# A change to a kernel

A Trainium2 kernel in raw Bass. Each change is traced through the code before it is run; then its result is given, and at the end why.

## The inputs

From the reference program:

~~~python
D_MODEL = 1024
BATCH = 1
SEQ = 256
DEPTH = 1
DEC_BATCH = 8
DEC_SEQ = 16
PAST_LEN = 256
CHUNK = 64
Q_BLOCK = 128
N_MEM = 256
H_MLA = 8
Q_LORA = 256
KV_LORA = 128
NOPE_DIM = 64
ROPE_DIM = 32
V_DIM = 64
ROPE_THETA = 10000.0
MLA_SCALE = (NOPE_DIM + ROPE_DIM) ** -0.5
H_FOX = 8
HD_FOX = 64
FOX_SCALE = HD_FOX ** -0.5
FORGET_BIAS_INIT = 3.0
H_MEM = 4
HD_MEM = 128
MEM_SCALE = HD_MEM ** -0.5
N_BRANCH = 3
N_EXPERTS = 64
TOP_K = 8
N_GROUPS = 8
TOPK_GROUPS = 4
D_EXPERT = 256
D_SHARED = 256
ROUTED_SCALE = 2.5
ALPHA = (2 * DEPTH) ** 0.25
BETA = (8 * DEPTH) ** -0.25
NORM_EPS = 1e-5
NEG_INF = -1e30
IN_WIDTHS = (Q_LORA, KV_LORA, ROPE_DIM, H_FOX * HD_FOX, H_FOX * HD_FOX, H_FOX * HD_FOX, H_FOX,
             H_MEM * HD_MEM, N_BRANCH * D_MODEL)
D_IN = sum(IN_WIDTHS)
kernel_name = "hybrid_mla_fox_memory_moe_stream_step"
~~~

The reference program's inputs, by name, type and shape:

~~~text
x_prompt: float32 [1, 256, 1024]
x_sample: float32 [8, 16, 1024]
mem_prompt: float32 [1, 256, 1024]
cache_mla_latent: float32 [1, 8, 256, 128]
cache_mla_krope: float32 [1, 8, 256, 32]
cache_fox_k: float32 [1, 8, 256, 8, 64]
cache_fox_v: float32 [1, 8, 256, 8, 64]
cache_fox_logf: float32 [1, 8, 256, 8]
cache_mem_k: float32 [1, 8, 256, 4, 128]
cache_mem_v: float32 [1, 8, 256, 4, 128]
ln1_g: float32 [1, 1024]
ln1_b: float32 [1, 1024]
w_in: float32 [1, 1024, 5544]
b_f: float32 [1, 8]
q_norm_g: float32 [1, 256]
w_q_up: float32 [1, 256, 768]
kv_norm_g: float32 [1, 128]
w_kv_up: float32 [1, 128, 1024]
w_mem_k: float32 [1, 1024, 512]
w_mem_v: float32 [1, 1024, 512]
w_br_mla: float32 [1, 512, 1024]
w_br_fox: float32 [1, 512, 1024]
w_br_mem: float32 [1, 512, 1024]
w_out: float32 [1, 1024, 1024]
ln2_g: float32 [1, 1024]
ln2_b: float32 [1, 1024]
w_router: float32 [1, 1024, 64]
router_bias: float32 [1, 64]
w_e_gate: float32 [1, 64, 1024, 256]
w_e_up: float32 [1, 64, 1024, 256]
w_e_down: float32 [1, 64, 256, 1024]
w_s_gate: float32 [1, 1024, 256]
w_s_up: float32 [1, 1024, 256]
w_s_down: float32 [1, 256, 1024]
~~~

## The kernel

This version passes the check below. Parts that the changes do not touch are left out, as marked.

~~~python
from contextlib import ExitStack
import numpy as np
import concourse.bass as bass
from concourse import mybir
F32 = mybir.dt.float32
I32 = mybir.dt.int32
ALU = mybir.AluOpType
ACT = mybir.ActivationFunctionType
AX = mybir.AxisListType.X
P = 128
D = 1024
KD = D // P
SEQ, NB, NQ, PAST, NMEM = 256, 8, 16, 256, 256
TT = 3
T = TT * P
H, HM = 8, 4
QL, KVL, RD, ND = 256, 128, 32, 64
CHUNK = 64
E, TOPK, NG, TG = 64, 8, 8, 4
FE = 256
CAP = 64
PAIRS = E // 2
CHUNK_CAP = 32
MORE = 92
FIXED = PAIRS + 1
LAST = PAIRS + MORE // 4
EARLY = PAIRS // 2 - 2
COLS = E + MORE + 16
ALPHA = 2.0 ** 0.25
EPS = 1e-5
NEG = -1e30
MLA_SCALE = float(96 ** -0.5)
FOX_SCALE = 0.125
MEM_SCALE = float(128 ** -0.5)
OFF = {}
# ... lines 36 to 39 left out
CST = {}
# ... lines 41 to 46 left out
NCST = _c
NMASK = T + H * 256 + NB * P
MR = RD + 8
GATES = 24
MERGE = [(cb, br, m) for cb in range(2) for br in range(3) for m in range(4)]
# ... lines 52 to 63 left out
    def put(name, a):
        o, w = CST[name]
        c[:a.shape[0], o:o + w] = a
# ... lines 67 to 78 left out
    half = RD // 2
    inv = np.float32(10000.0) ** (-np.arange(half, dtype=np.float32) / np.float32(half))
    pos = np.concatenate([np.arange(SEQ), PAST + np.arange(P) % NQ]).astype(np.float32)
# ... lines 82 to 108 left out
def units():
    u = []
    for kind in ("mla", "fox"):
        for two in range(0, H, 2):
            for q in range(2):
                u += [(kind, "p", two, q, P, (q + 1) * P), (kind, "p", two + 1, q, P, (q + 1) * P)]
    for h in range(HM):
        for q in range(2):
            u.append(("mem", "p", h, q, P, NMEM))
    for b in range(NB):
        u += [("mla", "s", b, 0, P, 3 * P), ("fox", "s", b, 0, P, 3 * P), ("mem", "s", b, 0, P, NMEM)]
    return u
def values_at(U, n):
    kind, g, i = U[n][:3]
    return n + 1 if g == "p" and kind != "mem" and i % 2 == 0 else n
def w_units():
    w = []
    def both(name, col, n):
        w.append((name, 0, col, n))
        w.append((name, 4, col, n))
# ... lines 129 to 143 left out
def plan():
    U = units()
# ... lines 146 to 167 left out
    def gate_piece():
        n, k = pieces.pop(0)
        s.append(("P", "g", n) if k == KD - 2 else ("gpiece", n, k))
# ... lines 171 to 191 left out
            s.append(("T", "o", n - 4))
    while pieces:
        gate_piece()
    s += [("V", "b", cb, br, m) for cb, br, m in MERGE]
    for j in range(TT):
        s.append(("V", "out", j, 0))
        if j:
            s.append(("ln1apply", j - 1))
        if j == TT - 1:
            s += [("T", "x1", 0, 0), ("T", "x1", 0, 1)]
        s.append(("V", "out", j, 1))
        if j == TT - 1:
            s += [("T", "x1", 1, 0), ("T", "x1", 1, 1)]
        s.append(("ln1stats", j))
    s += [("ln1apply", TT - 1), ("V", "rt", 0), ("shpiece", 0)]
    s += [("T", "x1", TT - 1, 0), ("T", "x1", TT - 1, 1), ("V", "rt", 1), ("V", "router")]
    s += [("P", "sh", 0), ("shpiece", 1), ("P", "sh", 1), ("shpiece", 2), ("route",), ("V", "pos"), ("P", "sh", 2)]
    s += [("tables",), ("slots", 0), ("shpiece", 3), ("slots", 1), ("P", "sh", 3), ("shact",)]
    for j in range(TT):
        for half in range(2):
            if 2 * j + half < 3:
                s.append(("chunks", 2 * j + half))
            s.append(("V", "shd", j, half))
    return s
def build(nc, a, outs):
    U = units()
    PLAN = plan()
    WU = w_units()
    NW = 4
    pos_in = {}
    count = {"P": 0, "S": 0, "T": 0, "V": 0}
    for st in PLAN:
        if st[0] in count:
            pos_in[st] = count[st[0]]
            count[st[0]] += 1
    def done_at(*st):
        return pos_in[st] + 1
# ... lines 229 to 242 left out
    PROJ_STORES = 12
    first_of = {"lat": 0, "fk": 2, "fv": 4, "fq": 6, "mq": 8, "mk": 10, "mv": 12, "g": 14, "br": 26, "out": 32, "s_gate": 36, "s_up": 37, "s_down": 38}
    with ExitStack() as ctx:
        def region(name, cols):
            return ctx.enter_context(nc.sbuf_tensor(name, [P, cols], F32))
        def sem(name):
            return ctx.enter_context(nc.semaphore(name))
        class Space:
            def __init__(self, reg, cols, at=0):
                self.reg, self.cols, self.at = reg, cols, at
            def take(self, *shape):
                n = int(np.prod(shape))
                v = self.reg[:, self.at:self.at + n]
                self.at += n
                assert self.at <= self.cols, (self.at, self.cols)
                if len(shape) == 2:
                    v = v.rearrange("p (a b) -> p a b", b=shape[1])
                if len(shape) == 3:
                    v = v.rearrange("p (a b c) -> p a b c", b=shape[1], c=shape[2])
                return v
# ... lines 263 to 265 left out
        x_sb = region("x_sb", 3072)[:, :].rearrange("p (j d) -> p j d", j=TT)
        xT = region("xT", 3072)[:, :].rearrange("p (k t) -> p k t", k=KD)
        R_O = region("branch_out", o_cols)
        R_Y = region("merge", y_cols)
        R_W = region("weight_ring", w_cols)
        R_A = region("arena", a_cols)
        R_M = region("small", m_cols)
        idx = ctx.enter_context(nc.sbuf_tensor("idx", [P, 8], I32))
        table = ctx.enter_context(nc.sbuf_tensor("table", [1, 96], I32))
        def cc(name, rows=P):
            o, w = CST[name]
            return cst[0:rows, o:o + w]
# ... lines 278 to 281 left out
        A = Space(R_A, a_cols)
# ... lines 283 to 304 left out
        OE = Space(R_O, o_cols)
        memT = OE.take(KD, 256)
        wukT = OE.take(4, P)
        YE = Space(R_Y, y_cols)
# ... lines 309 to 314 left out
        B = Space(R_A, a_cols, late)
# ... lines 316 to 320 left out
        L = Space(lngb, lngb_cols)
# ... lines 322 to 327 left out
        Y = Space(R_Y, y_cols)
# ... lines 329 to 334 left out
        M = Space(R_M, m_cols)
# ... lines 336 to 343 left out
        rt = M.take(3, 128)
        mark_fr = M.at
        FR = M.take(T)
        FX = M.take(256)
        LH = M.take(256)
# ... lines 349 to 354 left out
        yT = R_Y[:, :].rearrange("p (k t) -> p k t", k=KD)
        N = Space(R_Y, y_cols)
# ... lines 357 to 361 left out
        TGP = R_W[:, 6144:6144 + TT * COLS * 3].rearrange("p (j x) -> p j x", j=TT)
# ... lines 363 to 365 left out
        counts, chunks, first, more_n = (N.take(1) for _ in range(4))
# ... lines 367 to 374 left out
        XO = Space(R_O, o_cols)
# ... lines 376 to 381 left out
        back = [XO.take(T) for _ in range(2)]
        xg = [R_M[:, mark_fr:mark_fr + D], R_W[:, 2 * D:3 * D]]
        yo = [R_W[:, i * D:(i + 1) * D] for i in range(2)]
        tokens = R_W[:, 3 * D:3 * D + T]
        SH = Space(R_O, o_cols, after_onehot)
        sh_sil, sh_up = SH.take(2, T), SH.take(2, T)
# ... lines 388 to 394 left out
        gates_dram = nc.dram_tensor("gates", (GATES, P, T), F32, kind="Internal").ap()
        x1_dram = nc.dram_tensor("x1_rows", (T, D), F32, kind="Internal").ap()
        ps = {r: [ctx.enter_context(nc.psum_tensor(f"ps_{r}{i}", [P, 512], F32)) for i in range(2)] for r in "PSTV"}
        done = {r: sem(f"{r}_done") for r in "PSTV"}
        free = {r: sem(f"{r}_free") for r in "PSTV"}
# ... lines 400 to 446 left out
        hidden_ready = sem("hidden_ready")
# ... lines 448 to 454 left out
        back_ready = sem("back_ready")
# ... lines 456 to 467 left out
        down_done = sem("down_done")
        yo_ready = sem("yo_ready")
        summed = sem("summed")
        added = sem("added")
# ... lines 472 to 479 left out
        pairs_over = sem("pairs_over")
        last_summed = sem("last_summed")
        last_added = sem("last_added")
# ... lines 483 to 489 left out
        }
        def rowblocks(m, k0, nk, c0, n):
            return m[k0 * P:(k0 + nk) * P, c0:c0 + n].rearrange("(k p) n -> p k n", p=P)
        def gate_buffer(n):
            return n if n < 4 else 4 + (n - 4) % KD
        def unit_stage(n):
            return U[n][4], U[n][5] // P
        def if_more(eng):
            eng.wait_ge(flag_ready, 1)
            n = eng.value_load(table[0:1, MORE:MORE + 1], min_val=0, max_val=MORE)
            return eng.If(n > 4)
        def strips(q, quad):
            return [(h * CHUNK_CAP, CHUNK_CAP, h) for h in range(4)] if quad else [(h * CAP, CAP, 2 * q + h) for h in range(2)]
        tiles = [ps["V"][0], ps["V"][1], ps["S"][1]]
        scaled = [R_A[:, j * D:(j + 1) * D] for j in range(TT)]
        squares = R_A[:, 6144:6144 + D]
        row_sum, neg_mean, square_sum = rt[:, 2, 0:6], rt[:, 2, 8:8 + TT], rt[:, 2, 16:16 + TT]
        def ln2_scale(eng, j):
            return eng.scalar_tensor_tensor(scaled[j], x_sb[:, j, :], neg_mean[:, j:j + 1], lngb[:, 0:D], ALU.add, ALU.mult)
        def ln2_shift(eng, j):
            return eng.scalar_tensor_tensor(x_sb[:, j, :], scaled[j], rst[:, j:j + 1], lngb[:, D:2 * D], ALU.mult, ALU.add)
        block = ctx.enter_context(nc.Block())
        def w_load(eng, n):
            name, k0, c0, w = WU[n] if len(WU[n]) == 4 else WU[n] + (0, 0, 0)
            if n >= NW:
                ring = last_use[n - NW][0]
                eng.wait_ge(done[ring], done_at(*last_use[n - NW]))
            s = n % NW
            if n >= first_of["s_gate"]:
                dst, src = ((sh_gate, rowblocks(a["w_s_gate"][0], 0, KD, 0, FE)), (sh_upw, rowblocks(a["w_s_up"][0], 0, KD, 0, FE)),
                            (sh_down, rowblocks(a["w_s_down"][0], 0, 2, 0, D)))[n - first_of["s_gate"]]
                eng.dma_start(dst, src).then_inc(w_loaded[s], 16)
                return
            eng.dma_start(wring[:, s, :, 0:w], rowblocks(d_of[name], k0, 4, c0, w)).then_inc(w_loaded[s], 16)
        @block.sync
        def _(sp):
# ... lines 526 to 576 left out
            for j in range(TT):
                sp.dma_start(x_sb[:, j, :], xs[j]).then_inc(x_loaded[j], 16)
            for n in range(14, 14 + NW):
                w_load(sp, n)
            def wait_unit(kind, b, ring, group="s"):
                n = next(i for i, u in enumerate(U) if u[:3] == (kind, group, b))
                sp.wait_ge(done[ring], done_at("V", "o", n) if ring == "V" else n + 1)
# ... lines 584 to 625 left out
            sp.wait_ge(x1_ready, TT)
            sp.dma_start(x1_dram.rearrange("(j p) d -> p j d", p=P), x_sb).then_inc(x1_stored, 16)
            sp.dma_start(lngb[:, 0:D], a["ln2_g"].to_broadcast([P, D])).then_inc(ln2_loaded, 16)
            sp.dma_start(lngb[:, D:2 * D], a["ln2_b"].to_broadcast([P, D])).then_inc(ln2_loaded, 16)
            sp.wait_ge(done["P"], done_at("P", "sh", 3))
            sp.dma_start(tokens, a["consts"][:, NCST:NCST + T]).then_inc(tokens_loaded, 16)
            with sp.Fori(1, PAIRS // 2) as i:
# ... lines 633 to 640 left out
            for j in range(TT):
                sp.wait_ge(out_ready[j], 1)
                sp.dma_start(ys[j], x_sb[:, j, :]).then_inc(y_out, 16)
            sp.wait_ge(y_out, 16 * TT)
        def store_pair(eng, name, src):
            eng.dma_start(flat_out("p_" + name, 2), src[:, 0:2, :]).then_inc(stored, 16)
            eng.dma_start(flat_out("s_" + name, 1), src[:, 2:3, :]).then_inc(stored, 16)
        def flat_out(name, nj):
            o = outs[name]
            nd = len(o.shape)
            if nd == 4:
                return o.rearrange("o b s c -> (o b s) c").rearrange("(j p) c -> p j c", p=P)
            return o.rearrange("o b s h c -> (o b s) (h c)").rearrange("(j p) c -> p j c", p=P)
        @block.gpsimd
        def _(pool):
            nc.gpsimd.memset(qcat[RD:64], 0.0).then_inc(rows_set, 1)
            nc.gpsimd.memset(kcat[RD:64], 0.0).then_inc(rows_set, 1)
            nc.gpsimd.memset(fqA[64:66], 1.0).then_inc(rows_set, 1)
            nc.gpsimd.memset(fkA[64:66], 1.0).then_inc(rows_set, 1)
            pool.wait_ge(lat_ready, 1)
            store_pair(pool, "mla_latent", latn)
            store_pair(pool, "mla_krope", kr_rot)
            pool.wait_ge(logf_ready, 1)
            store_pair(pool, "fox_logf", lf_new)
            pool.wait_ge(free["P"], done_at("P", "fk", 2))
            store_pair(pool, "fox_k", fk_tok)
            pool.wait_ge(free["P"], done_at("P", "fv", 2))
            store_pair(pool, "fox_v", fv_tok)
            pool.wait_ge(free["P"], done_at("P", "mk", 1))
            pool.dma_start(flat_out("p_mem_k", 2), mk_tok).then_inc(stored, 16)
            pool.wait_ge(free["P"], done_at("P", "mv", 1))
            pool.dma_start(flat_out("p_mem_v", 2), mv_tok).then_inc(stored, 16)
            pool.wait_ge(stored, 16 * PROJ_STORES)
            pool.wait_ge(done["V"], done_at("V", "out", TT - 1, 1))
            nc.gpsimd.memset(TGP, 0.0).then_inc(tgp_cleared, 1)
            pool.wait_ge(tgp_cleared, 1)
            nc.gpsimd.memset(tgp[:, :, :, 2], -1.0).then_inc(tgp_cleared, 1)
            nc.gpsimd.memset(xg[0], 0.0).then_inc(xg_cleared, 1)
            nc.gpsimd.memset(back[1], 0.0).then_inc(back_ready, 1)
            pool.wait_ge(x1_stored, 16)
            pool.wait_ge(xg_cleared, 1)
            def gather(n, q):
                pool.wait_ge(idx_ready, n + 1)
                if not isinstance(n, int) or n >= 2:
                    pool.wait_ge(xg_turned, 2 * n - 2)
                pool.sem_inc(gathers_started, 1)
                pool.indirect_dma_start(xg[q], None, x1_dram, bass.IndirectOffsetOnAxis(ap=idx[:, q:q + 1], axis=0),
                                        bounds_check=T - 1, oob_is_err=False).then_inc(xg_loaded[q], 16)
            gather(0, 0)
            pool.wait_ge(done["P"], done_at("P", "sh", 3))
            nc.gpsimd.memset(yo[1], 0.0).then_inc(yo_ready, 2)
            nc.gpsimd.memset(xg[1], 0.0).then_inc(xg_cleared, 1)
            pool.wait_ge(xg_cleared, 2)
            gather(1, 1)
            gather(2, 0)
            with pool.Fori(0, EARLY) as i:
                for q in range(2):
                    gather(i * 2 + q + 3, 1 - q)
            for n in range(2 * EARLY + 3, FIXED):
                gather(n, n % 2)
            pool.wait_ge(xg_loaded[0], 16 * (FIXED // 2 + 1))
            pool.wait_ge(xg_loaded[1], 16 * (FIXED // 2))
            with if_more(pool):
                for n in range(FIXED, FIXED + 3):
                    gather(n, n % 2)
                with pool.Fori(0, (LAST - FIXED) // 2) as i:
                    for p in range(2):
                        gather(i * 2 + p + FIXED + 3, p)
                pool.wait_ge(xg_loaded[0], 16 * (LAST // 2 + 2))
                pool.wait_ge(xg_loaded[1], 16 * (LAST // 2 + 2))
        @block.tensor
        def _(pe):
            mm = nc.tensor.matmul
            def bank(st):
                n = pos_in[st]
                if n >= 2:
                    pe.wait_ge(free[st[0]], n - 1)
                return ps[st[0]][n % 2]
            def w_wait(n):
                s = n % NW
                per = [0 if WU[m][0] == "lat" else 16 for m in range(n + 1) if m % NW == s]
                pe.wait_ge(w_loaded[s], sum(per))
                return wring[:, s]
            def tr(out, in_, n):
                return nc.tensor.transpose(out, in_, ident[0:n, 0:n])
            def tok_major(st, first, src, j, w):
                out = bank(st)
                for k in range(KD):
                    if k % 4 == 0:
                        slot = w_wait(first + k // 4) if st[1] != "lat" else wring[:, k // 4]
                    if st == ("P", "lat", 0) and k % 2 == 0:
                        pe.wait_ge(lat_loaded[k // 2], 32)
                    last = mm(out[:, 0:w], src[:, k, j * P:(j + 1) * P], slot[:, k % 4, 0:w], start=(k == 0), stop=(k == KD - 1))
                last.then_inc(done["P"], 1)
            def feat_major(st, first, m):
                out = bank(st)
                for k in range(KD):
                    if k % 4 == 0:
                        slot = w_wait(first + k // 4)
                    last = mm(out[:, 0:T], slot[:, k % 4, m * P:(m + 1) * P], xT[:, k, :], start=(k == 0), stop=(k == KD - 1))
                last.then_inc(done["P"], 1)
# ... lines 742 to 775 left out
            def values(n):
# ... lines 777 to 810 left out
                last.then_inc(done["V"], 1)
            def gate_products(n, k0):
                st = ("P", "g", n)
                out = bank(st) if k0 == 0 else ps["P"][pos_in[st] % 2]
                slot = w_wait(first_of["g"] + (n // 4) * 2 + k0 // 4)
                m = n % 4
                for k in (k0, k0 + 1):
                    last = mm(out[:, 0:T], slot[:, k % 4, m * P:(m + 1) * P], xT[:, k, :], start=(k == 0), stop=(k == KD - 1))
                if k0 == KD - 2:
                    last.then_inc(done["P"], 1)
            def slot_tokens(n, par, quad=False):
                w = 12 if quad else 6
                pe.wait_ge(onehot_built, n + 1)
                for j in range(TT):
                    last = mm(ps["S"][0][:, 0:w], onehot[par][:, j].rearrange("p h c -> p (h c)"), pcol[par][:, j, 0:w],
                              start=(j == 0), stop=(j == TT - 1))
                last.then_inc(slots_done, 1)
            def more_chunks(k):
# ... lines 829 to 832 left out
                    last.then_inc(chunks_done, 1)
                elif k == 1:
                    pe.wait_ge(chunks_ready, 1)
                    mm(ps["S"][1][0:E, 0:1], cc("strict")[0:E, 0:E], chunks[0:E, :], start=True, stop=True).then_inc(chunks_done, 1)
                else:
                    pe.wait_ge(begun_ready, 1)
                    mm(ps["S"][1][:, 0:MORE], cc("ones")[0:E, 0:P], shift[0:E, :], start=True, stop=True)
                    mm(ps["S"][1][0:1, P:P + MORE], cc("tok")[0:E, 0:1], is_in[0:E, :], start=True, stop=True)
                    mm(ps["S"][1][0:1, P + MORE:P + MORE + 1], cc("ones")[0:E, 0:1], chunks[0:E, :], start=True, stop=True).then_inc(chunks_done, 1)
            def shared_products(m, first):
                st = ("P", "sh", m)
                out = bank(st) if first else ps["P"][pos_in[st] % 2]
                if first:
                    w_wait(first_of["s_gate"] + m // 2)
                    pe.wait_ge(free["T"], done_at("T", "x1", 1, 1))
                else:
                    pe.wait_ge(free["T"], done_at("T", "x1", 2, 1))
                ts = slice(0, 256) if first else slice(256, T)
                wv = (sh_gate, sh_upw)[m // 2]
                for k in range(KD):
                    last = mm(out[:, ts], wv[:, k, (m % 2) * P:(m % 2 + 1) * P], xT[:, k, ts], start=(k == 0), stop=(k == KD - 1))
                if not first:
                    last.then_inc(done["P"], 1)
            for st in PLAN:
                ring, key = st[0], st[1:]
                if ring == "T":
                    if key[0] == "lat":
                        j = key[1]
                        pe.wait_ge(ident_loaded, 16)
# ... lines 862 to 944 left out
                        two, r0 = h // 2, (h % 2) * 64
                        pe.wait_ge(free["P"], done_at("P", "qn", two))
                        pe.wait_ge(uk_loaded, 16)
                        out = bank(st)
                        mm(out[:, 0:P], wukT[r0:r0 + 64, two, :], qn_up[r0:r0 + 64, two % 2, 0:P], start=True, stop=True).then_inc(done["P"], 1)
                    elif key[0] == "g":
                        gate_products(key[1], KD - 2)
                    elif key[0] == "sh":
                        shared_products(key[1], False)
                elif ring == "shpiece":
                    shared_products(key[0], True)
                elif ring == "gpiece":
                    gate_products(*key)
                elif ring == "S":
                    n = key[0]
                    if n == 0:
                        pe.wait_ge(masks_loaded, 48)
                        pe.wait_ge(kcat_ready, 1)
                        pe.wait_ge(free["P"], done_at("P", "qa", H - 1))
                    scores(n)
# ... lines 965 to 970 left out
                elif ring == "V":
# ... lines 972 to 996 left out
                    elif key[0] == "b":
                        _, cb, br, m = key
                        pe.wait_ge(free["T"], done_at("T", "o", len(U) - 1))
                        slot = w_wait(first_of["br"] + cb * 3 + br)
                        out = bank(st)
                        for k in range(4):
                            last = mm(out[:, 0:T], slot[:, k, m * P:(m + 1) * P], oT[:, br, k, :], start=(k == 0), stop=(k == 3))
                        last.then_inc(done["V"], 1)
                    elif key[0] == "out":
                        _, j, half = key
                        out = bank(st)
                        for k in range(KD):
                            pe.wait_ge(free["V"], done_at("V", "b", k // 4, 2, k % 4))
                            if k % 4 == 0:
                                slot = w_wait(first_of["out"] + half * 2 + k // 4)
                            last = mm(out[:, :], yT[:, k, j * P:(j + 1) * P], slot[:, k % 4, :], start=(k == 0), stop=(k == KD - 1))
                        last.then_inc(done["V"], 1)
                    elif key[0] == "rt":
                        ts = slice(256, T) if key[1] else slice(0, 256)
                        pe.wait_ge(free["T"], done_at("T", "x1", 1 + key[1], 1))
                        pe.wait_ge(router_loaded, 32)
                        out = bank(st)
                        for k in range(KD // 2):
                            for h in range(2):
                                last = mm(out[h * 64:(h + 1) * 64, ts], w_rt[:, h * 4 + k, :], xT[:, h * 4 + k, ts], start=(k == 0), stop=(k == KD // 2 - 1))
                        last.then_inc(done["V"], 1)
                    elif key[0] == "router":
                        out = bank(st)
                        for j in range(TT):
                            pe.wait_ge(free["V"], done_at("V", "rt", j // 2))
                            last = mm(out[:, j * E:(j + 1) * E], rT[:, j * P:(j + 1) * P], cc("stack"), start=True, stop=True)
                        last.then_inc(done["V"], 1)
                    elif key[0] == "pos":
                        pe.wait_ge(mask_ready, 1)
                        out = bank(st)
                        for j in range(TT):
                            for jj in range(j):
                                mm(out[:, j * E:(j + 1) * E], cc("ones")[:, 0:P], mask[:, jj, :], start=(jj == 0), stop=False)
                            last = mm(out[:, j * E:(j + 1) * E], cc("strict"), mask[:, j, :], start=(j == 0), stop=True)
                        last.then_inc(done["V"], 1)
                    elif key[0] == "shd":
                        _, j, half = key
                        pe.wait_ge(hidden_ready, 1)
                        w_wait(first_of["s_down"])
                        out = bank(st)
                        for m in range(2):
                            last = mm(out[:, :], sh_sil[:, m, j * P:(j + 1) * P], sh_down[:, m, half * 512:(half + 1) * 512],
                                      start=(m == 0), stop=(m == 1))
                        last.then_inc(done["V"], 1)
            def turn(n, q, count):
                pe.wait_ge(xg_loaded[q], 16 * count)
                if not isinstance(n, int):
                    pe.wait_ge(xgT_ready, 2 * n)
                xv = xg[q].rearrange("c (d k) -> c k d", k=KD)
                for half in range(2):
                    for k in range(4):
                        last = nc.tensor.transpose(ps["T"][half][:, k * P:(k + 1) * P], xv[:, half * 4 + k, :], ident)
                    last.then_inc(xg_turned, 1)
            def step(n, q, loaded, quad=False, turned=None, listed=False, lists=None):
                pe.wait_ge(xgT_ready, 2 * n + 2)
                for sems, w, bank, finished in ((gate_loaded, ew_gate, ps["P"][0], gate_done), (up_loaded2, ew_up, ps["P"][1], up_done)):
                    for c, at in loaded:
                        pe.wait_ge(sems[c], at)
                    for k in range(KD):
                        for r, wide, h in strips(q, quad):
                            last = mm(bank[r:r + wide, 0:256], xgT[q][:, k, r:r + wide], w[h][:, k, :], start=(k == 0), stop=(k == KD - 1))
                    last.then_inc(finished, 1)
                if turned is not None:
                    turn(n + 1, 1 - q, turned)
                pe.wait_ge(hid_ready, n + 1)
                pe.wait_ge(idx_ready, n + 3 if lists is None else lists)
                for m in range(2):
                    last = nc.tensor.transpose(ps["S"][0][:, m * P:(m + 1) * P], hid.rearrange("c (f m) -> c m f", m=2)[:, m, :], ident)
                last.then_inc(hid_turned, 1)
                pe.wait_ge(yo_ready, 2 * n + 2)
                pe.wait_ge(back_ready, n + 1)
                for k in range(6):
                    if k >= 2:
                        pe.wait_ge(added, 6 * n + 4 + k)
                    mm(tiles[k % 3][:, :], back[1 - q][:, (k // 2) * P:(k // 2 + 1) * P], yo[1 - q][:, (k % 2) * 512:(k % 2 + 1) * 512],
                       start=True, stop=True).then_inc(summed, 1)
                pe.wait_ge(hidT_ready, n + 1)
                if listed:
                    slot_tokens(n + 3, 1 - q, quad or (isinstance(n, int) and n + 3 >= PAIRS))
                for c, at in loaded:
                    pe.wait_ge(down_loaded[c], at)
                for half in range(2):
                    pe.wait_ge(added, 6 * n + 10 + half)
                    for m in range(2):
                        for r, wide, h in strips(q, quad):
                            last = mm(ps["V"][half][r:r + wide, :], hidT[:, m, r:r + wide],
                                      ew_down[h][:, m, half * 512:(half + 1) * 512], start=(m == 0), stop=(m == 1))
                    last.then_inc(down_done, 1)
# ... lines 1090 to 1101 left out
            with if_more(pe):
                for n in range(FIXED, FIXED + 2):
                    slot_tokens(n, n % 2, True)
                turn(FIXED, FIXED % 2, FIXED // 2 + 1)
                slot_tokens(FIXED + 2, FIXED % 2, True)
                with pe.Fori(0, (LAST - FIXED) // 2) as i:
                    for p in range(2):
                        at = 32 * (PAIRS // 2 + 2) + (i * 2 + p) * 32
                        step(i * 2 + p + FIXED, 1 - p, [(0, at), (1, at)], quad=True, turned=i + (FIXED + 1) // 2 + 1, listed=True)
            pe.wait_ge(pairs_over, 2)
            for k in range(6):
                if k >= 3:
                    pe.wait_ge(last_added, k - 2)
                mm(tiles[k % 3][:, :], back[0][:, (k // 2) * P:(k // 2 + 1) * P], yo[0][:, (k % 2) * 512:(k % 2 + 1) * 512],
                   start=True, stop=True).then_inc(last_summed, 1)
        @block.scalar
        def _(act):
            chain = [0]
            def link(ins):
                chain[0] += 1
                ins.then_inc(act_step, 1)
                act.wait_ge(act_step, chain[0])
            gates = {"made": 0, "stored": 0}
            def store_gates():
                n = gates["stored"]
                if n < gates["made"]:
                    act.wait_ge(free["P"], done_at("P", "g", n))
                    act.dma_start(gates_dram[n], estage).then_inc(gates_stored, 16)
                    gates["stored"] += 1
            def load_gate(n):
                cb, br, m = MERGE[n]
                g = (br * 2 + cb) * 4 + m
                act.wait_ge(gates_stored, 16 * (g + 1))
                act.dma_start(egate[gate_buffer(n)], gates_dram[g]).then_inc(gates_loaded[gate_buffer(n)], 16)
# ... lines 1136 to 1138 left out
            for st in PLAN:
# ... lines 1140 to 1228 left out
                elif ring == "ln1stats":
                    j = key[0]
                    act.wait_ge(lnv_ready, j + 1)
                    fn(rst[:, j:j + 1], rt[:, 0, 2 * j + 1:2 * j + 2], ACT.Sqrt, bias=eps).then_inc(rstd1_ready, 1)
                elif st == ("V", "router"):
                    act.wait_ge(z_ready, 1)
                    fn(sel, sc, ACT.Exp, scale=-1.0).then_inc(ez_ready, 1)
            def pair(n, q):
                act.wait_ge(gate_done, n + 1)
                fn(sil, ps["P"][0][:, 0:256], ACT.Silu).then_inc(silu_ready, 1)
                act.wait_ge(back_ready, n + 2)
                for half in range(2):
                    act.wait_ge(down_done, 2 * n + half + 1)
                    fn(yo[q][:, half * 512:(half + 1) * 512], ps["V"][half][:, :], ACT.Copy, scale=now_info[:, q, 1:2])\
                        .then_inc(yo_ready, 1)
            with act.Fori(0, EARLY) as i:
                for q in range(2):
                    pair(i * 2 + q, q)
            for n in range(2 * EARLY, FIXED):
                pair(n, n % 2)
            act.wait_ge(yo_ready, 2 * FIXED + 2)
            with if_more(act):
                with act.Fori(0, (LAST - FIXED) // 2) as i:
                    for p in range(2):
                        pair(i * 2 + p + FIXED, 1 - p)
                act.wait_ge(yo_ready, 2 * LAST + 2)
            act.sem_inc(pairs_over, 1)
            for j in range(TT):
                act.wait_ge(mean_ready, j + 1)
                fn(squares, x_sb[:, j, :], ACT.Square, bias=neg_mean[:, j:j + 1], accum_out=square_sum[:, j:j + 1]).then_inc(square_ready, 1)
                act.wait_ge(square_ready, j + 1)
                fn(rst[:, j:j + 1], square_sum[:, j:j + 1], ACT.Sqrt, bias=eps, scale=1.0 / D).then_inc(rstd1_ready, 1)
        @block.vector
        def _(dve):
            V = nc.vector
            steps = {dve_step: 0, more_step: 0}
            now = [dve_step]
            def link(ins):
                steps[now[0]] += 1
                ins.then_inc(now[0], 1)
                dve.wait_ge(now[0], steps[now[0]])
            def rope(out, src, cos, sin, t):
                a1, a2 = src[..., 0:16], src[..., 16:32]
                link(V.tensor_tensor(t[0], a1, cos, ALU.mult))
                link(V.tensor_tensor(t[1], a2, sin, ALU.mult))
                link(V.tensor_tensor(out[..., 0:16], t[0], t[1], ALU.subtract))
                link(V.tensor_tensor(t[0], a1, sin, ALU.mult))
                link(V.tensor_tensor(t[1], a2, cos, ALU.mult))
                link(V.tensor_tensor(out[..., 16:32], t[0], t[1], ALU.add))
# ... lines 1278 to 1297 left out
            def norm_stats(j):
                st6 = rt[:, 1, 16 * j:16 * j + 12]
                link(V.bn_stats(st6[:, 0:6], x_sb[:, j, 0:512]))
                link(V.bn_stats(st6[:, 6:12], x_sb[:, j, 512:D]))
                V.bn_aggr(rt[:, 0, 2 * j:2 * j + 2], st6).then_inc(lnv_ready, 1)
            def norm_apply(j, base, ready):
                xv = x_sb[:, j, :]
                dve.wait_ge(lnv_ready, base + j + 1)
                link(V.scalar_tensor_tensor(xv, xv, rt[:, 0, 2 * j:2 * j + 1], lngb[:, 0:D], ALU.subtract, ALU.mult))
                dve.wait_ge(rstd1_ready, base + j + 1)
                link(V.reciprocal(rst[:, j:j + 1], rst[:, j:j + 1]))
                V.scalar_tensor_tensor(xv, xv, rst[:, j:j + 1], lngb[:, D:2 * D], ALU.mult, ALU.add).then_inc(ready, 1)
# ... lines 1310 to 1328 left out
                link(V.tensor_tensor(rep, rep, cc("before").unsqueeze(1).to_broadcast([P, TT, E]), ALU.mult))
# ... lines 1330 to 1359 left out
            def tables():
                dve.wait_ge(free["V"], done_at("V", "pos"))
                link(V.tensor_scalar(tgp[:, :, 0:E, 2], rep, -1.0, None, ALU.add))
# ... lines 1363 to 1365 left out
                    link(V.tensor_copy(counts[0:E], ps["S"][1][0:E, 0:1]))
# ... lines 1367 to 1369 left out
                    link(V.tensor_copy(first[0:E], ps["S"][1][0:E, 0:1]))
# ... lines 1371 to 1376 left out
                    V.tensor_copy(table[0:1, 0:MORE + 1], ps["S"][1][0:1, P:P + MORE + 1]).then_inc(flag_ready, 1)
                    link(V.tensor_scalar(offs, ps["S"][1][:, 0:MORE], 4096.0, None, ALU.add))
            def more_columns(lo, hi):
                dve.wait_ge(flag_ready, 1)
                for i in range(lo, hi):
                    e = dve.value_load(table[0:1, i:i + 1], min_val=0, max_val=E - 1)
                    ins = V.tensor_copy(tgp[:, :, E + i:E + i + 1, :].rearrange("p j o c -> p j (o c)"),
                                        tgp[:, :, bass.ds(e, 1), :].rearrange("p j o c -> p j (o c)"))
                link(ins)
                at = tgp[:, :, E + lo:E + hi, 2]
                link(V.tensor_tensor(at, at, offs[:, lo:hi].unsqueeze(1).to_broadcast([P, TT, hi - lo]), ALU.subtract))
            def build_onehot(n, par, quad=False):
                strips_n, wide = (4, CHUNK_CAP) if quad else (2, CAP)
                first_col = E + (n - PAIRS) * 4 if quad else 2 * n
                V.tensor_copy(pcol[par][:, :, 0:3 * strips_n], tgp[:, :, bass.ds(first_col, strips_n), :].rearrange("p j h c -> p j (h c)"))\
                    .then_inc(column_copied, 1)
                dve.wait_ge(column_copied, n + 1)
                iota = cc("iota")[:, 0:wide].unsqueeze(1).to_broadcast([P, strips_n, wide])
                for j in range(TT):
                    pos = pcol[par][:, j, 0:3 * strips_n].rearrange("p (h c) -> p h c", c=3)[:, :, 2:3].to_broadcast([P, strips_n, wide])
                    oh = onehot[par][:, j].rearrange("p h c -> p (h c)").rearrange("p (h c) -> p h c", c=wide)
                    ins = V.tensor_tensor(oh, iota, pos, ALU.is_equal)
                ins.then_inc(onehot_built, 1)
# ... lines 1400 to 1412 left out
            for st in PLAN:
# ... lines 1414 to 1524 left out
                    V.tensor_reduce(mx[0:rows, n:n + 1], ps["S"][n % 2][0:rows, 0:nk * P], AX, ALU.max, negate=True)\
# ... lines 1526 to 1530 left out
                    dve.sem_inc(free["S"], 1)
# ... lines 1532 to 1621 left out
                    if key[0] == 1:
                        build_onehot(2, 0)
                elif ring == "chunks":
                    more_chunks(key[0])
                elif ring == "route":
                    route()
                elif ring == "tables":
                    tables()
                elif ring == "shact":
                    dve.wait_ge(free["P"], done_at("P", "sh", 3))
                    V.tensor_tensor(sh_sil, sh_sil, sh_up, ALU.mult).then_inc(hidden_ready, 1)
            def take_turned(n, par):
                for half in range(2):
                    dve.wait_ge(xg_turned, 2 * n + half + 1)
                    V.tensor_copy(xgT[par][:, half * 4:half * 4 + 4, :], ps["T"][half][:, :].rearrange("p (k c) -> p k c", k=4)).then_inc(xgT_ready, 1)
            def pair(n, q, quad=False, turned=True, listed=True, built=True):
                dve.wait_ge(silu_ready, n + 1)
                dve.wait_ge(up_done, n + 1)
                V.tensor_tensor(hid, sil, ps["P"][1][:, 0:256], ALU.mult).then_inc(hid_ready, 1)
                if turned:
                    take_turned(n + 1, 1 - q)
                dve.wait_ge(hid_turned, n + 1)
                V.tensor_copy(hidT.rearrange("p m c -> p (m c)"), ps["S"][0][:, 0:256]).then_inc(hidT_ready, 1)
                for k in range(6):
                    dve.wait_ge(summed, 6 * n + k + 1)
                    add_tile(k).then_inc(added, 1)
                V.tensor_copy(now_info[:, q, :], info[:, bass.ds(n, 1), :].rearrange("p o c -> p (o c)")).then_inc(now_copied, 1)
                dve.wait_ge(now_copied, n + 1)
                V.tensor_scalar(back[q], tokens, now_info[:, q, 0:1], None, ALU.is_equal).then_inc(back_ready, 1)
                if listed:
                    copy_slots(n + 3, 1 - q, quad or (isinstance(n, int) and n + 3 >= PAIRS))
# ... lines 1653 to 1656 left out
            def add_tile(k):
                xv = x_sb[:, k // 2, (k % 2) * 512:(k % 2 + 1) * 512]
                return V.tensor_tensor(xv, xv, tiles[k % 3][:, :], ALU.add)
# ... lines 1660 to 1667 left out
            for n in range(2 * EARLY, FIXED):
                pair(n, n % 2, quad=n >= PAIRS, turned=n + 1 < FIXED, listed=n + 3 < FIXED, built=n + 4 < FIXED)
            dve.wait_ge(added, 6 * FIXED + 6)
            dve.wait_ge(back_ready, FIXED + 1)
            with if_more(dve):
                now[0] = more_step
# ... lines 1674 to 1679 left out
                copy_slots(FIXED + 2, FIXED % 2, True)
                build_onehot(FIXED + 3, 1 - FIXED % 2, True)
                with dve.Fori(0, (LAST - FIXED) // 2) as i:
                    for p in range(2):
                        pair(i * 2 + p + FIXED, 1 - p, quad=True)
                dve.wait_ge(added, 6 * LAST + 6)
                dve.wait_ge(back_ready, LAST + 1)
                now[0] = dve_step
            dve.sem_inc(pairs_over, 1)
            def take_last(j):
                for k in (2 * j, 2 * j + 1):
                    dve.wait_ge(last_summed, k + 1)
                    xv = x_sb[:, j, (k % 2) * 512:(k % 2 + 1) * 512]
                    V.tensor_tensor_reduce(xv, xv, tiles[k % 3][:, :], 1.0, 0.0, ALU.add, ALU.add, row_sum[:, k:k + 1]).then_inc(last_added, 1)
                dve.wait_ge(last_added, 2 * j + 2)
                V.tensor_scalar(neg_mean[:, j:j + 1], row_sum[:, 2 * j:2 * j + 1], row_sum[:, 2 * j + 1:2 * j + 2], -1.0 / D,
                                ALU.add, ALU.mult).then_inc(mean_ready, 1)
            def inverse(j):
                dve.wait_ge(rstd1_ready, TT + j + 1)
                return V.reciprocal(rst[:, j:j + 1], rst[:, j:j + 1])
            for j in range(TT):
                take_last(j)
            dve.wait_ge(ln2_loaded, 32)
            dve.wait_ge(mean_ready, TT)
            for j in range(TT):
                link(ln2_scale(V, j))
                link(inverse(j))
                ln2_shift(V, j).then_inc(out_ready[j], 1)
_INS = ["x_t", "mem_t", "w_lat", "w_uk_t", "fox_k_t", "mem_k_t", "latent_t", "krope_t", "x_prompt", "x_sample",
        "cache_mla_latent", "cache_fox_v", "cache_fox_logf", "cache_mem_v", "ln1_g", "ln1_b", "w_in", "b_f", "q_norm_g", "w_q_up",
        "kv_norm_g", "w_kv_up", "w_mem_k", "w_mem_v", "w_br_mla", "w_br_fox", "w_br_mem", "w_out", "ln2_g", "ln2_b",
        "w_router", "router_bias", "w_e_gate", "w_e_up", "w_e_down", "w_s_gate", "w_s_up", "w_s_down"]
_OUTS = [("y_prompt", (1, 256, 1024)), ("y_sample", (8, 16, 1024)), ("p_mla_latent", (1, 1, 256, 128)),
# ... lines 1713 to 1716 left out
def kernel(**inputs):
# ... lines 1718 to 1721 left out
    for name, v in list(inputs.items()) + list(layouts(inputs).items()):
# ... lines 1723 to 1726 left out
        a[name] = nc.dram_tensor(name, v.shape, F32, kind="ExternalInput").ap()
    arrays["consts"] = constants()
    a["consts"] = nc.dram_tensor("consts", (P, NCST + T + NMASK), F32, kind="ExternalInput").ap()
    outs = {n: nc.dram_tensor(n, s, F32, kind="ExternalOutput").ap() for n, s in _OUTS}
# ... lines 1731 to 1734 left out
~~~

## The check

Each version is built for the chip and then run in the instruction-level simulator with its race detector on. The run must end, and the outputs must be finite and agree with the reference within bounds. A version can fail by a data race, a semaphore race, a deadlock, NaN or inf, wrong values, a read of memory that it has not written, or a refusal by the build. The simulator fills memory that was never written with NaN and refuses most reads of bytes that still belong to an earlier tile. The race detector takes semaphore waits and drains, with what follows from them, as order. Queue order serves between TensorE's matmuls and transposes, except in the row-tile case below; on another engine it does not order a compute instruction's write after an earlier compute instruction's read, whatever the distance. It also counts as data races, when nothing orders them, two engines on one PSUM bank and 32-partition quadrant, reads included; two matmuls from different row tiles of one tiling mode into one bank and quadrant; and two Pool instructions in which different Q7 cores both read or both write the same 16 partitions, the cores being counted from each operand's start partition. A wait on an engine's compute instruction covers its earlier compute instructions. Most reads of SBUF or PSUM bytes last written under another tensor's name are refused, padding included.

## Change 1, to the kernel above

~~~diff
--- before.py
+++ after.py
@@ -198,15 +198,13 @@
         if j:
             s.append(("ln1apply", j - 1))
         if j == TT - 1:
-            s += [("T", "x1", 0, 0), ("T", "x1", 0, 1)]
+            s += [("T", "x1", 0, 0), ("T", "x1", 0, 1), ("outpiece",), ("T", "x1", 1, 0), ("T", "x1", 1, 1)]
         s.append(("V", "out", j, 1))
-        if j == TT - 1:
-            s += [("T", "x1", 1, 0), ("T", "x1", 1, 1)]
         s.append(("ln1stats", j))
-    s += [("ln1apply", TT - 1), ("V", "rt", 0), ("shpiece", 0)]
-    s += [("T", "x1", TT - 1, 0), ("T", "x1", TT - 1, 1), ("V", "rt", 1), ("V", "router")]
-    s += [("P", "sh", 0), ("shpiece", 1), ("P", "sh", 1), ("shpiece", 2), ("route",), ("V", "pos"), ("P", "sh", 2)]
-    s += [("tables",), ("slots", 0), ("shpiece", 3), ("slots", 1), ("P", "sh", 3), ("shact",)]
+    s += [("ln1apply", TT - 1), ("V", "rt", 0), ("shpiece", 0, 0, KD)]
+    s += [("T", "x1", TT - 1, 0), ("T", "x1", TT - 1, 1), ("shpiece", 1, 0, 3), ("V", "rt", 1), ("V", "router")]
+    s += [("P", "sh", 0), ("shpiece", 1, 3, KD), ("P", "sh", 1), ("shpiece", 2, 0, KD), ("route",), ("V", "pos"), ("P", "sh", 2)]
+    s += [("tables",), ("slots", 0), ("shpiece", 3, 0, KD), ("slots", 1), ("P", "sh", 3), ("shact", 0), ("shact", 1)]
     for j in range(TT):
         for half in range(2):
             if 2 * j + half < 3:
@@ -500,6 +498,7 @@
             return eng.If(n > 4)
         def strips(q, quad):
             return [(h * CHUNK_CAP, CHUNK_CAP, h) for h in range(4)] if quad else [(h * CAP, CAP, 2 * q + h) for h in range(2)]
+        LAST_SUMS = [0, 2, 4, 1, 3, 5]
         tiles = [ps["V"][0], ps["V"][1], ps["S"][1]]
         scaled = [R_A[:, j * D:(j + 1) * D] for j in range(TT)]
         squares = R_A[:, 6144:6144 + D]
@@ -839,9 +838,19 @@
                     mm(ps["S"][1][:, 0:MORE], cc("ones")[0:E, 0:P], shift[0:E, :], start=True, stop=True)
                     mm(ps["S"][1][0:1, P:P + MORE], cc("tok")[0:E, 0:1], is_in[0:E, :], start=True, stop=True)
                     mm(ps["S"][1][0:1, P + MORE:P + MORE + 1], cc("ones")[0:E, 0:1], chunks[0:E, :], start=True, stop=True).then_inc(chunks_done, 1)
-            def shared_products(m, first):
+            def out_products(st, k0, k1):
+                _, _, j, half = st
+                out = bank(st) if k0 == 0 else ps["V"][pos_in[st] % 2]
+                for k in range(k0, k1):
+                    pe.wait_ge(free["V"], done_at("V", "b", k // 4, 2, k % 4))
+                    if k % 4 == 0:
+                        slot = w_wait(first_of["out"] + half * 2 + k // 4)
+                    last = mm(out[:, :], yT[:, k, j * P:(j + 1) * P], slot[:, k % 4, :], start=(k == 0), stop=(k == KD - 1))
+                if k1 == KD:
+                    last.then_inc(done["V"], 1)
+            def shared_products(m, first, k0=0, k1=KD):
                 st = ("P", "sh", m)
-                out = bank(st) if first else ps["P"][pos_in[st] % 2]
+                out = bank(st) if first and k0 == 0 else ps["P"][pos_in[st] % 2]
                 if first:
                     w_wait(first_of["s_gate"] + m // 2)
                     pe.wait_ge(free["T"], done_at("T", "x1", 1, 1))
@@ -849,7 +858,7 @@
                     pe.wait_ge(free["T"], done_at("T", "x1", 2, 1))
                 ts = slice(0, 256) if first else slice(256, T)
                 wv = (sh_gate, sh_upw)[m // 2]
-                for k in range(KD):
+                for k in range(k0, k1):
                     last = mm(out[:, ts], wv[:, k, (m % 2) * P:(m % 2 + 1) * P], xT[:, k, ts], start=(k == 0), stop=(k == KD - 1))
                 if not first:
                     last.then_inc(done["P"], 1)
@@ -951,8 +960,10 @@
                         gate_products(key[1], KD - 2)
                     elif key[0] == "sh":
                         shared_products(key[1], False)
+                elif ring == "outpiece":
+                    out_products(("V", "out", TT - 1, 1), 0, 4)
                 elif ring == "shpiece":
-                    shared_products(key[0], True)
+                    shared_products(key[0], True, *key[1:])
                 elif ring == "gpiece":
                     gate_products(*key)
                 elif ring == "S":
@@ -1003,14 +1014,7 @@
                             last = mm(out[:, 0:T], slot[:, k, m * P:(m + 1) * P], oT[:, br, k, :], start=(k == 0), stop=(k == 3))
                         last.then_inc(done["V"], 1)
                     elif key[0] == "out":
-                        _, j, half = key
-                        out = bank(st)
-                        for k in range(KD):
-                            pe.wait_ge(free["V"], done_at("V", "b", k // 4, 2, k % 4))
-                            if k % 4 == 0:
-                                slot = w_wait(first_of["out"] + half * 2 + k // 4)
-                            last = mm(out[:, :], yT[:, k, j * P:(j + 1) * P], slot[:, k % 4, :], start=(k == 0), stop=(k == KD - 1))
-                        last.then_inc(done["V"], 1)
+                        out_products(st, 4 if key[1:] == (TT - 1, 1) else 0, KD)
                     elif key[0] == "rt":
                         ts = slice(256, T) if key[1] else slice(0, 256)
                         pe.wait_ge(free["T"], done_at("T", "x1", 1 + key[1], 1))
@@ -1036,10 +1040,10 @@
                         last.then_inc(done["V"], 1)
                     elif key[0] == "shd":
                         _, j, half = key
-                        pe.wait_ge(hidden_ready, 1)
                         w_wait(first_of["s_down"])
                         out = bank(st)
                         for m in range(2):
+                            pe.wait_ge(hidden_ready, m + 1)
                             last = mm(out[:, :], sh_sil[:, m, j * P:(j + 1) * P], sh_down[:, m, half * 512:(half + 1) * 512],
                                       start=(m == 0), stop=(m == 1))
                         last.then_inc(done["V"], 1)
@@ -1108,11 +1112,17 @@
                     for p in range(2):
                         at = 32 * (PAIRS // 2 + 2) + (i * 2 + p) * 32
                         step(i * 2 + p + FIXED, 1 - p, [(0, at), (1, at)], quad=True, turned=i + (FIXED + 1) // 2 + 1, listed=True)
-            pe.wait_ge(pairs_over, 2)
-            for k in range(6):
-                if k >= 3:
-                    pe.wait_ge(last_added, k - 2)
-                mm(tiles[k % 3][:, :], back[0][:, (k // 2) * P:(k // 2 + 1) * P], yo[0][:, (k % 2) * 512:(k % 2 + 1) * 512],
+                pe.wait_ge(yo_ready, 2 * LAST + 1)
+                pe.wait_ge(back_ready, LAST + 1)
+                pe.wait_ge(added, 6 * LAST + 6)
+            pe.wait_ge(yo_ready, 2 * FIXED + 1)
+            pe.wait_ge(back_ready, FIXED + 1)
+            pe.wait_ge(added, 6 * FIXED + 6)
+            for n, k in enumerate(LAST_SUMS):
+                if n >= 3:
+                    pe.wait_ge(pairs_over, 2)
+                    pe.wait_ge(last_added, n - 2)
+                mm(tiles[n % 3][:, :], back[0][:, (k // 2) * P:(k // 2 + 1) * P], yo[0][:, (k % 2) * 512:(k % 2 + 1) * 512],
                    start=True, stop=True).then_inc(last_summed, 1)
         @block.scalar
         def _(act):
@@ -1628,8 +1638,9 @@
                 elif ring == "tables":
                     tables()
                 elif ring == "shact":
-                    dve.wait_ge(free["P"], done_at("P", "sh", 3))
-                    V.tensor_tensor(sh_sil, sh_sil, sh_up, ALU.mult).then_inc(hidden_ready, 1)
+                    m = key[0]
+                    dve.wait_ge(free["P"], done_at("P", "sh", 2 + m))
+                    V.tensor_tensor(sh_sil[:, m, :], sh_sil[:, m, :], sh_up[:, m, :], ALU.mult).then_inc(hidden_ready, 1)
             def take_turned(n, par):
                 for half in range(2):
                     dve.wait_ge(xg_turned, 2 * n + half + 1)
@@ -1686,12 +1697,13 @@
                 dve.wait_ge(back_ready, LAST + 1)
                 now[0] = dve_step
             dve.sem_inc(pairs_over, 1)
-            def take_last(j):
-                for k in (2 * j, 2 * j + 1):
-                    dve.wait_ge(last_summed, k + 1)
-                    xv = x_sb[:, j, (k % 2) * 512:(k % 2 + 1) * 512]
-                    V.tensor_tensor_reduce(xv, xv, tiles[k % 3][:, :], 1.0, 0.0, ALU.add, ALU.add, row_sum[:, k:k + 1]).then_inc(last_added, 1)
-                dve.wait_ge(last_added, 2 * j + 2)
+            def take_last(n):
+                k = LAST_SUMS[n]
+                dve.wait_ge(last_summed, n + 1)
+                xv = x_sb[:, k // 2, (k % 2) * 512:(k % 2 + 1) * 512]
+                V.tensor_tensor_reduce(xv, xv, tiles[n % 3][:, :], 1.0, 0.0, ALU.add, ALU.add, row_sum[:, k:k + 1]).then_inc(last_added, 1)
+            def block_mean(j):
+                dve.wait_ge(last_added, TT + j + 1)
                 V.tensor_scalar(neg_mean[:, j:j + 1], row_sum[:, 2 * j:2 * j + 1], row_sum[:, 2 * j + 1:2 * j + 2], -1.0 / D,
                                 ALU.add, ALU.mult).then_inc(mean_ready, 1)
             def inverse(j):
@@ -1699,6 +1711,9 @@
                 return V.reciprocal(rst[:, j:j + 1], rst[:, j:j + 1])
             for j in range(TT):
                 take_last(j)
+            for j in range(TT):
+                take_last(TT + j)
+                block_mean(j)
             dve.wait_ge(ln2_loaded, 32)
             dve.wait_ge(mean_ready, TT)
             for j in range(TT):
~~~

### Trace

1. The hunks, in order.
- `plan()`: both `("T","x1",1,*)` entries move ahead of `("V","out",2,1)`, with a new `("outpiece",)` before them; `shpiece` gains k bounds, piece 1 is cut at k=3, and `shact` becomes two entries.
- A new `LAST_SUMS = [0, 2, 4, 1, 3, 5]`.
- A new `out_products(st, k0, k1)` over a `ps["V"]` bank; `shared_products` gains `k0, k1` over a `ps["P"]` bank.
- Dispatch of `outpiece`, `shpiece` and `out`.
- `shd` waits `hidden_ready` per m.
- TensorE tail: `pairs_over` moves to n >= 3; new waits on `yo_ready`, `back_ready` and `added`; tiles are indexed by n (`ps["V"][0]`, `ps["V"][1]`, `ps["S"][1]`).
- VectorE: `shact` per m; `take_last(n)` in the new order; `block_mean(j)`.

2. The split of `out 2 1`. Does the piece take its bank safely? `bank(st)` waits `free["V"] >= n - 1` with n the ring position of `("V","out",2,1)`, so the use two places before is free. Only rings in `count` are numbered, and `outpiece` is not one, so positions hold. The piece runs k = 0..3 with `start` at k=0. The later call runs k = 4..7, sets `slot` at k=4 and increments `done["V"]` at `k1 == KD`. Between them stand transposes into `ps["T"]`, which are other banks. The Trainium skill (PSUM) says a `first_mm` clears bits in its own bank and written quadrants only, so the open group keeps its partial sum. Closed.

3. Can the earlier `x1 1` transposes block? They follow `ln1apply 1`, which stands before `outpiece` in the plan and rests on `out 1 *` and `ln1stats 1`, both earlier. `out 2 1` is not needed for them. No cycle in the printed lines; the T handling itself is left out.

4. The split of `shpiece 1`. At k = 0..2, `bank(st)` waits `free["P"]` up to the position before `sh 0`, the last gate; `sh 1` uses the other bank from `sh 0`. `("P","sh",0)` then writes columns 256:384 of the other bank. The second piece, `shpiece 1, 3, KD`, has k0=3, so `ps["P"][pos_in[st] % 2]` is the same bank, with no `start`. The sum runs k=0..2, then 3..7. Its waits on `w_wait` and `free["T"]` are repeated in both pieces. The order holds.

5. `shact`. Entry m waits `free["P"] >= done_at("P","sh",2+m)`, then multiplies `sh_sil[:, m, :]` by `sh_up[:, m, :]` in SBUF, `[128, 384]` each, legal on VectorE. `sh 2` with `sh 0` gives m=0; `sh 3` with `sh 1` gives m=1. The evacuating lines are left out, so which engine frees each bank is not settled here. `hidden_ready` goes 1, 2. `shd` at m=0 waits 1 and at m=1 waits 2, before its read of `sh_sil[:, 1]`. As every `shd` reaches m=1, later expert products into `ps["P"]` still come after `free["P"]` for `sh 3`. Closed by `pe.wait_ge(hidden_ready, m + 1)`.

6. Tail counts. `FIXED = 32 + 1 = 33`. `yo_ready` starts at 2 from the Pool memset of `yo[1]`, then gains two per pair. Pair 32 has q=0: its half 0 brings 2 + 64 + 1 = 67, its half 1 brings 68. `back_ready` starts at 1 and reaches 34 after pair 32. For `added`, `step` wants `6 * n + 4 + k`, so six increments precede the pairs; after 33 pairs it is 6 + 198 = 204. The new waits are 67, 34 and 204.

7. Are the operands of the first three sums ready? n=0,1,2 take k=0,2,4, each with `yo[0][:, 0:512]`, half 0. Count 67 covers that write. `back[0]` is covered by 34. The sums at n=3,4,5 read `yo[0][:, 512:1024]` and wait `pairs_over` 2, which ScalarE raises only after `yo_ready` 68. The reads are ordered.

8. Are the destinations free? n=0 writes `tiles[0] = ps["V"][0]`. Its last readers are ScalarE's half-0 copy of pair 32 (count 67) and VectorE's adds (204): covered. n=2 writes `ps["S"][1]`, last read by `add_tile`, covered by 204. n=1 writes `tiles[1] = ps["V"][1]`. ScalarE's pair 32 does `fn(yo[q][:, half * 512:(half + 1) * 512], ps["V"][half][:, :], ACT.Copy, ...)` with half=1, reading `ps["V"][1]` and raising `yo_ready` to 68. TensorE has waited only for 67.

9. Does another wait supply that order? `back_ready` 34 comes before ScalarE's copies, since `act.wait_ge(back_ready, n + 2)` with n=32 wants 34. `added` 204 is VectorE work that does not follow the half-1 copy. `step(32)` waits `yo_ready` only to 66. `pairs_over` is now waited at `n >= 3`, and `last_added` likewise. `if_more(pe)` waits `flag_ready`, which is long past. The fixed-loop lines 1090 to 1101 are partly unseen; nothing printed there raises the wait to 68. If the conditional branch is taken, the same shape returns with `2 * LAST + 1`, again one short of pair LAST-1's half 1.

10. Consequence of 8 and 9. Matmul n=1 overwrites all 128 partitions and 512 columns of `ps["V"][1]` while ScalarE may still be copying the down product out of it. The old `pe.wait_ge(pairs_over, 2)` before the loop ordered this. The Trainium skill (PSUM) names TensorE write against ScalarE read in one bank and quadrant as a collision, whose reader gets wrong data. The 67 was chosen for the half of `yo` that is read, but the bank it writes belongs to the other half.

11. Remaining tail. `take_last(n)` for n=0..2 fills row_sum 0, 2, 4; n=3..5 fills 1, 3, 5. `block_mean(j)` waits `last_added >= 4 + j`, so both columns 2j and 2j+1 are written before it. Tiles reused at n=3,4,5 wait `last_added` 1, 2, 3. `mean_ready` still rises once per j, and ScalarE's `Square` reads `x_sb[:, j, :]` after it. These close.

12. Weighing. The plan splits and the `shact` split hold on the printed lines. The unordered pair is the n=1 tail matmul against ScalarE's half-1 read of `ps["V"][1]`; no schedule orders it through a wait. The forecast is that the race detector reports a data race on that PSUM bank before any output comparison matters.

Verdict before the run: it fails with a data race (chance of passing: 4 in 100).

### Result

The version failed with a data race.

~~~text
PsumBankConflict: PSUM bank conflict (core 0): PE WRITE(ps_V1) and the earlier Activation READ(ps_V1) both use PSUM bank 7, partitions 0-31, and nothing orders them: the earlier instruction is Activation instruction #318 and engine PE is only synchronized with Activation instructions through #317.
Prior Instruction I-6006 : ACT Activation wait:S[down_done]>=66 out=[dt.float32@weight_ring_set+512:[[8192, 128], [1, 512]]] in=[dt.float32@ps_V1_set:[[512, 128], [1, 512]], 0, dt.float32@merge_set+2084:[[3072, 128], [1, 1]], 0] func=ActivationFunctionType.Copy  update:S[yo_ready]++1
Current Instruction I-5399 :  PE Matmult out=[dt.float32@ps_V1_set:[[512, 128], [1, 512]]] in=[dt.float32@weight_ring_set:[[8192, 128], [1, 512]], dt.float32@branch_out_set+3712:[[4608, 128], [1, 128]]] start_tensor_calc=True stop_tensor_calc=True tile_size=(128, 128) tile_position=(0, 0)  update:S[last_summed]++1
~~~

## Trying a fix

Step 8 found this: the PE WRITE(ps_V1) is tail sum n=1, and Activation #318 is pair 32's half-1 copy, `down_done` 66, raising `yo_ready` to 68. The wait for 67 reaches only #317. A repair by this wait needs 68, and `2 * LAST + 2` inside the conditional, where 68 has long passed.

~~~diff
--- before.py
+++ after.py
@@ -1113,8 +1113,8 @@
                         at = 32 * (PAIRS // 2 + 2) + (i * 2 + p) * 32
                         step(i * 2 + p + FIXED, 1 - p, [(0, at), (1, at)], quad=True, turned=i + (FIXED + 1) // 2 + 1, listed=True)
-                pe.wait_ge(yo_ready, 2 * LAST + 1)
+                pe.wait_ge(yo_ready, 2 * LAST + 2)
                 pe.wait_ge(back_ready, LAST + 1)
                 pe.wait_ge(added, 6 * LAST + 6)
-            pe.wait_ge(yo_ready, 2 * FIXED + 1)
+            pe.wait_ge(yo_ready, 2 * FIXED + 2)
             pe.wait_ge(back_ready, FIXED + 1)
             pe.wait_ge(added, 6 * FIXED + 6)
~~~

Count 68, or `2 * LAST + 2` on the taken branch, includes the last half-1 copy, so all three first tiles are free. ScalarE reaches it without any tail sum: `down_done` 66 and `back_ready` 34 come earlier, so no cycle arises. The sums still precede the `pairs_over` wait, and the other splits stay. The remaining risk is a later tail fault, such as `take_last` or `block_mean`, whose printed waits appear complete. Chance of passing: 91 in 100.

The patched version passed the check.

The run confirms that count 68 removes the conflict; the patched version was not run on a chip, and the branch count was not tested alone. The patch cures it but adds order: n=0 needs only 67. "The sums still precede the `pairs_over` wait" holds for the first three only. These now wait for the counts behind `pairs_over`, giving up the overlap with the half-1 copy. Waiting just before n=1, with the branch count handled, would keep n=0 early (not run).

## Why change 1 failed

The rule comes from the Trainium skill's PSUM page: TensorE writing a bank and quadrant that ScalarE reads at the same time raises `PSUM_COLLISION`. Before the change, `pe.wait_ge(pairs_over, 2)` stood ahead of all the tail sums, and ScalarE raised its part only after its last copy. A chip would be exposed to wrong data when the two overlap, and also when the matmul overwrites the bank before the copy has read it (not run).

The trace in hindsight. The forecast was right. Steps 8 and 9 decided it, and they hold. The 204 for `added` includes an initial 6 that rests on an unprinted increment inferred from `6 * n + 4 + k`. The result settles step 9's doubt about the unseen fixed-loop lines: nothing there raised the order far enough. Step 9's claim about the conditional branch was not reported by the run. Steps 3 and 5 leaned on left-out lines; the patched version keeps those plan and `shact` edits, so the check raised nothing against them.

To carry over. When a wait on a finished pipeline is loosened from its last increment to the one before, check the PSUM bank each early matmul writes, not only the SBUF half it reads, against the engine copy that the dropped increment covered.
